# Layer with long convolution, attention, Fourier mixing, gated merge and experts

A Trainium2 kernel in Tile, and a series of changes to it. Each change is traced through the code, then its result is given.

The kernel projects a 512-token input, applies a short convolution to form six `uc` tiles, and builds a long-convolution filter that `long_conv` applies as matmuls against transform tables. Attention and Fourier branches follow, then gated branch sums, an output projection and a loop over experts fed by indirect DMA. Precise matmuls use `mm3`, three products of hi and lo parts that `split` makes with a copy on the ScalarE and a subtraction on another engine. Working tiles share slots by tag: 26 of tag `h` in `heap`, 11 of tag `m` and 8 of tag `y` in `mpool`, and two PSUM banks each for `mm`, `b` and `t`. Dependencies between engines come from the tile accesses, and a slot passes to the next tile of its tag after the last access of the earlier one.

## The inputs

The reference program's inputs, by name, type and shape:

~~~text
x: float32 [1, 512, 1024]
p: float32 [1, 1, 512, 256]
norm1_g: float32 [1, 1024]
w_in: float32 [1, 1024, 6304]
b_gate: float32 [1, 4096]
hy_conv_w: float32 [1, 3, 768]
hy_conv_b: float32 [1, 768]
hf_w1: float32 [1, 33, 64]
hf_b1: float32 [1, 64]
hf_freq: float32 [1, 2, 64]
hf_w2: float32 [1, 64, 64]
hf_b2: float32 [1, 64]
hf_w3: float32 [1, 64, 1024]
hy_skip: float32 [1, 2, 256]
q_norm_g: float32 [1, 256]
w_uq: float32 [1, 256, 384]
kv_norm_g: float32 [1, 128]
w_ukv: float32 [1, 128, 512]
rpb: float32 [1, 4, 15, 31]
w_br: float32 [1, 4, 256, 1024]
w_out: float32 [1, 1024, 1024]
norm2_g: float32 [1, 1024]
w_router: float32 [1, 1024, 16]
w_e_gate: float32 [1, 16, 1024, 1024]
w_e_up: float32 [1, 16, 1024, 1024]
w_e_down: float32 [1, 16, 1024, 1024]
norm3_g: float32 [1, 1024]
w_ple_gate: float32 [1, 1024, 1024]
w_ple_proj: float32 [1, 256, 1024]
final_g: float32 [1024]
~~~

## The kernel

This version passes the check below. Parts that the changes do not touch are left out, as marked.

~~~python
import math
from contextlib import ExitStack, contextmanager
import numpy as np
import concourse.bass as bass
from concourse import mybir
F32 = mybir.dt.float32
F32R = mybir.dt.float32r
I32 = mybir.dt.int32
U32 = mybir.dt.uint32
AF = mybir.ActivationFunctionType
ALU = mybir.AluOpType
AX = mybir.AxisListType
PSUM = bass.MemoryType.PSUM
DRAM = bass.MemoryType.DRAM
D = 1024
T = 512
R, C = 8, 64
NE, CAP = 16, 64
EPS = 1e-6
NEG = -1.0e30
TWO_PI_1 = 6.28125
TWO_PI_2 = float(np.float32(2 * math.pi - 6.28125))
TWO_PI_3 = float(np.float32(2 * math.pi - 6.28125 - float(np.float32(2 * math.pi - 6.28125))))
MAGIC = 12582912.0
PI_CLAMP = 3.1415925
TP = np.arange(T)
NAT = (TP % R) * C + TP // R
PAR = np.array([r * C + 2 * c2 + par for par in range(2) for c2 in range(32) for r in range(8)])
NW = 18
BIG = 10
HEAP = 26
MB = 11
EP = 9
NP = 14
LP = 100
FN = (2, 4)
XW = (0, 3)
SQP = (0, 2)
LB, LS, LC = 100, 0, 100
JOBS = {0: [("b", LB, 1), ("b", LB, 2)], 1: [("s", LS, 0), ("b", LB, 3)], 2: [("c", LC, 0)], 3: [("s", LS, 1)], 4: [("c", LC, 1)], 5: [("s", LS, 2)], 6: [("c", LC, 2)], 7: [("s", LS, 3)], 8: [("c", LC, 3)], 9: [("s", LS, 4)], 10: [("c", LC, 4)], 11: [("s", LS, 5)], 12: [("c", LC, 5)], 13: [("s", LS, 6)], }
KS = 4
SOLO = (14, 15)
TPOOL = 1
NB0 = 1
SM = {}
def _smalls_layout():
    off = 0
    for name, n in (("g1", 8), ("bg", 32), ("cw0", 6), ("cw1", 6), ("cw2", 6), ("cb", 6), ("sk", 4), ("qg", 2),
                    ("kg", 1), ("g3", 8), ("g2", 8), ("fr0", 1), ("fr1", 1), ("fb1", 1), ("fb2", 1)):
        SM[name] = (off, n)
        off += n
    return off
NSM = _smalls_layout()
def shape_constants():
# ... lines 55 to 78 left out
    c["c_rope"] = np.stack([np.tile(co, (4, 1)), np.tile(si, (4, 1))], axis=1)
# ... lines 80 to 102 left out
    c["c_nat"] = np.tile(NAT[None, :], (128, 1))
    return {k: np.ascontiguousarray(v, dtype=np.float32) for k, v in c.items()}
def layouts(inp):
# ... lines 106 to 136 left out
    def put(name, v):
        off, n = SM[name]
        v = np.asarray(v).reshape(n, -1).T
        sm[:v.shape[0], off:off + n] = v
# ... lines 141 to 150 left out
    put("fr0", a["hf_freq"][0, 0])
    put("fr1", a["hf_freq"][0, 1])
    put("fb1", a["hf_b1"][0])
    put("fb2", a["hf_b2"][0])
    o["sm"] = sm
    o["hf_w1"] = a["hf_w1"][0]
# ... lines 157 to 171 left out
def body(tc, nc, A, out, dbg=None, stop=None):
    with ExitStack() as ctx:
        _body(ctx, tc, nc, A, out, dbg or {}, stop)
def _body(ctx, tc, nc, A, out, dbg, stop):
    act, dve, pool, pe, sp = nc.scalar, nc.vector, nc.gpsimd, nc.tensor, nc.sync
    def tap(name, ap, idx=None):
        if name in dbg:
            sp.dma_start(dbg[name] if idx is None else dbg[name][idx], ap)
    p0 = ctx.enter_context(tc.tile_pool(name="p0", bufs=1))
    dram = ctx.enter_context(tc.tile_pool(name="dram", bufs=1, space=DRAM))
    psum = ctx.enter_context(tc.tile_pool(name="psum", bufs=1, space=PSUM))
    NBANK = {"mm": 2, "pj": 1, "y": 1, "b": 2, "t": 2}
    def ps(tag):
        return psum.tile([128, 512], F32, name=f"ps_{tag}", tag=tag, bufs=NBANK[tag])
    sm = p0.tile([128, NSM], F32, name="sm")
    act.dma_start(sm, A["sm"])
    ident = p0.tile([128, 128], F32, name="ident")
    ones = p0.tile([128, 1], F32, name="ones")
    dve.memset(ones, 1.0)
    rfil = p0.tile([128, 4], F32, name="rfil")
    tiny = ctx.enter_context(tc.tile_pool(name="tiny", bufs=1))
    rbs = p0.tile([128, 512], F32, name="rbs")
    def S(name, i=0):
        o, n = SM[name]
        return sm[:, o + i:o + i + 1]
    hbg = p0.tile([128, 32], F32, name="hbg")
    dve.tensor_scalar(hbg, sm[:, SM["bg"][0]:SM["bg"][0] + 32], 0.5, None, op0=ALU.mult)
    def small(n, tag, dt=F32, bufs=8):
        return tiny.tile([128, 16], dt, name=tag, tag=tag, bufs=bufs)[:, :n]
    def rows(ap, b):
        return bass.AP(tensor=ap.tensor, offset=ap.offset + b * 16 * D, ap=[[D, 16], [C * D, 8], [1, D]])
    def rstd(v, scale, out=None, tag="r"):
# ... lines 204 to 211 left out
        for it in range(3):
            dve.tensor_mul(t, y, y)
            dve.scalar_tensor_tensor(t, t, -0.5, ve, op0=ALU.mult, op1=ALU.mult)
            if it == 2:
                y2 = out if out is not None else small(n, tag + "o", bufs=2)
            else:
                y2 = y
            dve.scalar_tensor_tensor(y2, t, 1.5, y, op0=ALU.add, op1=ALU.mult)
            y = y2
        return y
    def row_bcast(r, tag="b"):
        p = ps(tag)
        for b in range(4):
            pe.matmul(p[:, b * 128:(b + 1) * 128], r[:, b:b + 1].to_broadcast([128, 128]), ident,
                      start=True, stop=True)
        return p
    ring = ctx.enter_context(tc.tile_pool(name="ring", bufs=6))
    mpool = ctx.enter_context(tc.tile_pool(name="mp", bufs=1))
    def MT(name, dt=F32):
        return mpool.tile([128, 512], dt, name=name, tag="m", bufs=MB)
    def YT(name, dt=F32R):
        return mpool.tile([128, 512], dt, name=name, tag="y", bufs=8)
    ctxL = ctx.enter_context(ExitStack())
    ctxR = ctx.enter_context(ExitStack())
    hpool = ctxL.enter_context(tc.tile_pool(name="hT", bufs=1))
    wsp = ctxL.enter_context(tc.tile_pool(name="wsplit", bufs=2))
    gp = ctxL.enter_context(tc.tile_pool(name="gp", bufs=1))
    rb = ctxL.enter_context(tc.tile_pool(name="rb", bufs=4))
    ctxB = ctxR.enter_context(ExitStack())
    pin = ctxB.enter_context(tc.tile_pool(name="pin", bufs=8, side="right"))
    heap = ctxB.enter_context(tc.tile_pool(name="heap", bufs=HEAP, side="right"))
    def H(name, dt=F32):
        return heap.tile([128, 512], dt, name=name, tag="h")
    def PIN(name):
        return pin.tile([128, 512], F32, name=name, tag="p")
    def U_():
        return gp.tile([128, 528], F32, name="U", tag="U", bufs=2)
    wq = {}
    def wload(key, src):
        t = ring.tile([128, 1024], F32, name="w", tag="w")
        sp.dma_start(t, src)
        wq[key] = t
    def wsplit(key):
        raw = wq.pop(key)
        hi = wsp.tile([128, 1024], F32R, name="whi", tag="whi")
        act.copy(hi, raw)
        lo = wsp.tile([128, 1024], F32R, name="wlo", tag="wlo")
        dve.tensor_sub(lo, raw, hi.bitcast(F32))
        return hi, lo
    def split(name, v, alloc=H, eng=dve):
        n, w = v.shape
        hi = (YT if name == "ht" else alloc)(name + "h", F32R)[0:n, 0:w]
        lo = (YT if name == "P" else MT if name == "M" else alloc)(name + "l", F32R)[0:n, 0:w]
        act.copy(hi, v)
        eng.tensor_sub(lo, v, hi.bitcast(F32))
        return hi, lo
    def mms(p, w, ws, m, ms, start, stop):
        mm3(p, w[0][:, ws], w[1][:, ws], m[0][:, ms], m[1][:, ms], start, stop)
    act.dma_start(ident, A["c_id"])
    zt = H("zt")
    act.dma_start(zt[0:33], A["c_z"])
    w1 = H("w1")
    act.dma_start(w1[0:33, 0:64], A["hf_w1"])
    act.dma_start(w1[0:64, 64:128], A["hf_w2"])
    hhi = [hpool.tile([128, 512], F32R, name=f"hhi{k}") for k in range(8)]
    hlo = [hpool.tile([128, 512], F32R, name=f"hlo{k}") for k in range(8)]
    xt_ = []
    for i in range(4):
        t = ring.tile([128, 1024], F32, name="w", tag="w")
        sp.dma_start(t.rearrange("p (k t) -> p k t", k=2), A["xT"][:, 2 * i:2 * i + 2])
        if i in XW:
# ... lines 283 to 293 left out
    for k in range(8):
        x = xt_[k // 2][:, (k % 2) * 512:(k % 2 + 1) * 512]
        s2 = H("sq")
        if k in SQP:
            pool.tensor_mul(s2, x, x)
        else:
            act.activation(s2, x, AF.Square)
        if sq is None:
            sq = s2
        else:
            dve.tensor_add(sq, sq, s2)
    w3 = [H("w3a"), H("w3b")]
    for o in range(2):
        sp.dma_start(w3[o][0:64], A["hf_w3"][:, o * 512:(o + 1) * 512])
    win = []
    for i in range(4):
        t = YT("win", F32)
        sp.dma_start(t, A["c_win"][:, i])
        win.append(t)
    wload(2, A["w_in"][2])
    ht = []
    for i in range(4):
        t = H("ht")
        sp.dma_start(t, A["c_ht"][i])
        ht.append(t)
    for m in range(3, 6):
        wload(m, A["w_in"][m])
    p = ps("t")
    for b in range(4):
        pe.matmul(p[:, b:b + 1], sq[:, b * 128:(b + 1) * 128], ones, start=True, stop=True)
    act.copy(rbs, row_bcast(rstd(p[:, 0:4], 1.0 / D)))
    def sin_layer(p, fr, fb):
        a = H("sa")[0:64]
        dve.tensor_scalar(a, p, S(fb)[0:64], S(fr)[0:64], op0=ALU.add, op1=ALU.mult)
        k = H("sk")[0:64]
        dve.tensor_scalar(k, a, 1.0 / (2 * math.pi), MAGIC, op0=ALU.mult, op1=ALU.add)
        dve.tensor_scalar(k, k, MAGIC, None, op0=ALU.subtract)
        for c in (TWO_PI_1, TWO_PI_2, TWO_PI_3):
            dve.scalar_tensor_tensor(a, k, -c, a, op0=ALU.mult, op1=ALU.add)
        dve.tensor_scalar(a, a, PI_CLAMP, -PI_CLAMP, op0=ALU.min, op1=ALU.max)
        act.activation(a, a, AF.Sin)
        return a
    def mm3(p, whi, wlo, mhi, mlo, start, stop):
        pe.matmul(p, whi, mhi, start=start, stop=False)
        pe.matmul(p, whi, mlo, start=False, stop=False)
        pe.matmul(p, wlo, mhi, start=False, stop=stop)
    def proj(whi, wlo):
        p = ps("mm")
        for k in range(8):
            s = slice(k * 128, (k + 1) * 128)
            mm3(p, whi[:, s], wlo[:, s], hhi[k], hlo[k], k == 0, k == 7)
        return p
    def proj_in(m, dst, view=None):
        p = proj(*(w01[m] if m < 2 else wsplit(m)))
        if view is None:
            dve.tensor_mul(dst, p, rbs)
        else:
            dve.tensor_mul(view(dst), p.rearrange("p (c a r) -> p a c r", a=2, r=8),
                           rbs.rearrange("p (c a r) -> p a c r", a=2, r=8))
    UC = []
    for m in range(6):
        U = U_()
# ... lines 356 to 360 left out
        t1 = H("c1")
        act.activation(t1, U[:, 8:520], AF.Identity, bias=S("cb", m), scale=S("cw1", m))
        dve.scalar_tensor_tensor(t1, U[:, 0:512], S("cw0", m), t1, op0=ALU.mult, op1=ALU.add)
        uc = H("uc")
        ov = uc.rearrange("p (a c r) -> p a c r", a=2, r=8)
        u2 = U[:, 16:528].rearrange("p (c a r) -> p a c r", a=2, r=8)
        t2 = t1.rearrange("p (c a r) -> p a c r", a=2, r=8)
        for par in range(2):
            dve.scalar_tensor_tensor(ov[:, par], u2[:, par], S("cw2", m), t2[:, par], op0=ALU.mult, op1=ALU.add)
        tap("uc", uc, m)
        UC.append(uc)
        if m == FN[0]:
            p = ps("b")
            pe.matmul(p[0:64], w1[0:33, 0:64], zt[0:33], start=True, stop=True)
            h1 = sin_layer(p[0:64], "fr0", "fb1")
        if m == FN[1]:
            p = ps("b")
            pe.matmul(p[0:64], w1[0:64, 64:128], h1, start=True, stop=True)
            h2 = sin_layer(p[0:64], "fr1", "fb2")
    ht = [split("ht", t) for t in ht]
    Pt, Mt = [], []
    prs = ps("t")
    for i in range(4):
        fb = []
        for o in range(2):
            p = ps("b")
            pe.matmul(p, h2[:, i * 128:(i + 1) * 128], w3[o][0:64], start=True, stop=True)
            f = H("fb")
            dve.tensor_mul(f, p, win[i])
            fb.append(f)
        P_, M_, Q_ = H("P"), H("M"), H("Q")
        for o in range(2):
            s = slice(o * 256, (o + 1) * 256)
            dve.tensor_add(P_[:, s], fb[o][:, 0:256], fb[o][:, 256:512])
            dve.tensor_sub(M_[:, s], fb[o][:, 0:256], fb[o][:, 256:512])
            act.activation(fb[o], fb[o], AF.Square)
            pool.tensor_add(Q_[:, s], fb[o][:, 0:256], fb[o][:, 256:512])
        Pt.append(split("P", P_, eng=dve))
        Mt.append(split("M", M_, eng=dve))
        for j in range(4):
            pe.matmul(prs[:, i * 4 + j:i * 4 + j + 1], Q_[:, j * 128:(j + 1) * 128], ones, start=True, stop=True)
    q4 = small(16, "q4", bufs=1)
    act.copy(q4, prs[:, 0:16])
    rq = small(4, "rq", bufs=1)
    dve.tensor_reduce(rq, q4.rearrange("p (i j) -> p j i", i=4), axis=AX.X, op=ALU.add)
    rstd(rq, 1.0, out=rfil)
    tap("rfil", rfil)
    KR, KI = [], []
    for fc in range(2):
        fs = slice(fc * 128, (fc + 1) * 128)
        fi = slice(256 + fc * 128, 256 + (fc + 1) * 128)
        for src, sl, dst in ((Pt, fs, KR), (Mt, fi, KI)):
            pr = []
            for par in (1, 0):
                p = ps("b")
                for j in range(2):
                    mms(p, ht[par * 2 + j], sl, src[par * 2 + j], slice(0, 512), j == 0, j == 1)
                if par:
                    od = H("od")
                    act.copy(od, p)
            kk = [MT("K0"), MT("K1")]
            dve.tensor_add(kk[0], p, od)
            dve.tensor_sub(kk[1], p, od)
            dst.append(kk)
    if stop == "filter":
        return
    hi_t = []
    for fc in range(2):
        r = []
        for tab in range(2):
            t = H("hi")
            sp.dma_start(t, A["c_hi"][fc, :, tab])
            r.append(t)
        hi_t.append(r)
    def long_conv(z, o):
        zt = []
        for par in range(2):
            p = ps("t")
            for j in range(2):
                for c in range(2):
                    pe.transpose(p[:, j * 256 + c * 128:j * 256 + (c + 1) * 128],
                                 z[c][:, par * 256 + j * 128:par * 256 + (j + 1) * 128], ident)
            zt.append(split("zt", p))
        Aq, Wq = [], []
        for fc in range(2):
            zz = []
            for tab in range(2):
                sl = slice(tab * 256 + fc * 128, tab * 256 + (fc + 1) * 128)
                p = ps("b")
                for par in range(2):
                    for j in range(2):
                        mms(p[:, par * 256:(par + 1) * 256], ht[par * 2 + j], sl, zt[par],
                            slice(j * 256, (j + 1) * 256), j == 0, j == 1)
                od = H("od")
                act.copy(od[:, 0:256], p[:, 256:512])
                q = H("ZZ")
                dve.tensor_add(q[:, 0:256], p[:, 0:256], od[:, 0:256])
                dve.tensor_sub(q[:, 256:512], p[:, 0:256], od[:, 0:256])
                zz.append(q)
            zr, zi = zz
            s = slice(o * 256, (o + 1) * 256)
            y, m1 = H("yy"), H("m1")
            for h in range(2):
                hs = slice(h * 256, (h + 1) * 256)
                kr, ki = KR[fc][h][:, s], KI[fc][h][:, s]
                dve.tensor_mul(y[:, hs], zr[:, hs], kr)
                dve.tensor_mul(m1[:, hs], zi[:, hs], ki)
                dve.tensor_mul(zr[:, hs], zr[:, hs], ki)
                dve.tensor_mul(zi[:, hs], zi[:, hs], kr)
            dve.tensor_sub(y, y, m1)
            dve.tensor_add(zr, zr, zi)
            a_, w_ = H("AA"), H("WW")
            for t, v in ((a_, y), (w_, zr)):
                dve.tensor_add(t[:, 0:256], v[:, 0:256], v[:, 256:512])
                dve.tensor_sub(t[:, 256:512], v[:, 0:256], v[:, 256:512])
            Aq.append(a_)
            Wq.append(w_)
        res = []
        for c in range(2):
            p = ps("b")
            for par in range(2):
                n = 0
                for fc in range(2):
                    for tab, src in ((0, Aq), (1, Wq)):
                        pe.matmul(p[:, par * 256:(par + 1) * 256],
                                  src[fc][:, par * 256 + c * 128:par * 256 + (c + 1) * 128],
                                  hi_t[fc][tab][:, par * 256:(par + 1) * 256], start=n == 0, stop=n == 3)
                        n += 1
            t = H("cv")
            act.activation(t, p, AF.Identity, bias=0.0, scale=rfil[:, o * 2 + c:o * 2 + c + 1])
            dve.scalar_tensor_tensor(t, z[c], S("sk", o * 2 + c), t, op0=ALU.mult, op1=ALU.add)
            res.append(t)
        return res
    Y = {}
    @contextmanager
    def later(n):
        c = tc.cur_priority
        tc.cur_priority = c + n
        yield
        if not n:
            return
        tc.cur_priority = c
    def put_y(n, c, t):
        if "y" in dbg:
            t2 = H("ytap")
            act.copy(t2, t)
            tap("y", t2, n * 2 + c)
        hi = YT("yh")
        act.copy(hi, t)
        lo = YT("yl")
        dve.tensor_sub(lo, t, hi.bitcast(F32))
        Y[n, c] = hi, lo
    z = UC[4:6]
    cv = long_conv(z, 0)
# ... lines 515 to 526 left out
    M = [MT(f"M{d}") for d in range(8)]
    first = [True] * 8
    def gates(n):
        wbr = []
        for d in range(8):
            wload(("g", n, d), A["w_in"][18 + n * 8 + d])
            t = rb.tile([128, 256], F32, name="wb", tag="wb")
            sp.dma_start(t, A["w_br"][n * 8 + d])
            wbr.append(t)
        for d in range(8):
            bh = rb.tile([128, 256], F32R, name="bh", tag="bh", bufs=2)
            act.copy(bh, wbr[d])
            bl = rb.tile([128, 256], F32R, name="bl", tag="bl", bufs=2)
            dve.tensor_sub(bl, wbr[d], bh.bitcast(F32))
            p = proj(*wsplit(("g", n, d)))
            g = gp.tile([128, 512], F32, name="sg", tag="sg", bufs=3)
# ... lines 543 to 548 left out
            if first[d]:
                dve.scalar_tensor_tensor(M[d], g, 1.0, q, op0=ALU.add, op1=ALU.mult)
                first[d] = False
            else:
                dve.scalar_tensor_tensor(g, g, 1.0, q, op0=ALU.add, op1=ALU.mult)
                dve.tensor_add(M[d], M[d], g)
# ... lines 555 to 564 left out
    BM = {}
    for typ, (m0, nk, mt, mo) in enumerate(((64, 192, 0, 0), (0, 256, 0, 192), (0, 192, 1, 0))):
        for pair in range(2):
            t = H("BM")
            for hh in range(2):
                pool.tensor_add(t[:, hh * nk:(hh + 1) * nk], rpb[pair][:, hh * 256 + m0:hh * 256 + m0 + nk],
                                mk[mt][:, mo:mo + nk])
            BM[typ, pair] = t
# ... lines 573 to 593 left out
    KB = ((0, 24, 0), (8, 32, 1), (24, 32, 1), (40, 24, 2))
    PIECES = (((0, 64, 0, 0), (64, 192, 1, 0)), ((0, 128, 1, 0), (128, 256, 2, 0)),
              ((0, 128, 2, 0), (128, 256, 3, 0)), ((0, 128, 3, 0), (128, 192, 0, 64)))
    for pair in range(2):
        py = ps("y")
        for b in range(4):
            k0, nkc, typ = KB[b]
            nk = nkc * 8
            if b % 2 == 0:
                pb = [ps("b"), ps("b")]
                for bb in (b, b + 1):
                    kk0, kn = KB[bb][0] * 8, KB[bb][1] * 8
                    for hh in range(2):
                        hs = slice(hh * 64, (hh + 1) * 64)
                        pe.matmul(pb[hh][:, (bb % 2) * 256:(bb % 2) * 256 + kn],
                                  na[pair][hs, bb * 128:(bb + 1) * 128],
                                  na[2 + pair][hs, kk0:kk0 + kn], start=True, stop=True)
            s = H("s")
            sv = s[:, 0:2 * nk].rearrange("p (h k) -> p h k", h=2)
# ... lines 613 to 650 left out
    for k in range(2):
        t = H("wuq")
        sp.dma_start(t, A["w_uq"][:, k])
        wuq.append(split("wuq", t))
    wukv = H("wukv")
    sp.dma_start(wukv, A["w_ukv"])
    wukv = split("wukv", wukv)
    cs_, sq_ = [], []
    for i in range(3):
# ... lines 660 to 666 left out
    for b in range(4):
        s = slice(b * 128, (b + 1) * 128)
        pe.matmul(p[:, b:b + 1], sq_[0][:, s], ones, start=True, stop=False)
        pe.matmul(p[:, b:b + 1], sq_[1][:, s], ones, start=False, stop=True)
        pe.matmul(p[:, 4 + b:5 + b], sq_[2][:, s], ones, start=True, stop=True)
    rq_ = rstd(p[:, 0:4], 1.0 / 256, tag="q")
    rk_ = rstd(p[:, 4:8], 1.0 / 128, tag="k")
    cn = []
    pq = row_bcast(rq_)
    for i in range(2):
        t = H("cn")
        dve.scalar_tensor_tensor(t, cs_[i], S("qg", i), pq, op0=ALU.mult, op1=ALU.mult)
        cn.append(split("cn", t))
    pk = row_bcast(rk_)
    t = H("cn")
    dve.scalar_tensor_tensor(t, cs_[2], S("kg"), pk, op0=ALU.mult, op1=ALU.mult)
    cn.append(split("cn", t))
    every = slice(0, 512)
    p = PIN("kpe")
# ... lines 686 to 695 left out
    for m in range(4):
        p = ps("b")
        for k in range(2):
            mms(p, wuq[k], slice(m * 128, (m + 1) * 128), cn[k], every, k == 0, k == 1)
        if m < 2:
            act.copy(qT[2 * m][0:64], p[0:64])
            act.copy(qT[2 * m + 1][0:64], p[64:128])
        else:
            t = H("qpe")
            dve.tensor_mul(t, p, rope[m - 2])
# ... lines 706 to 709 left out
    for m in range(2):
        p = ps("b")
        mms(p, wukv, slice(m * 128, (m + 1) * 128), cn[2], every, True, True)
        act.copy(kT[2 * m][0:64], p[0:64])
        act.copy(kT[2 * m + 1][0:64], p[64:128])
    V = [H("V0"), H("V1")]
    for i in range(2):
        p = ps("b")
        for j in range(2):
            b = 2 * i + j
            mms(p[:, j * 256:(j + 1) * 256], cn[2], slice(b * 128, (b + 1) * 128), wukv, slice(256, 512), True, True)
        act.copy(V[i], p)
    sc = 96.0 ** -0.5
    for pair in range(2):
        PT = {}
        for hh in range(2):
            h = 2 * pair + hh
            q_, k_ = split("qT", qT[h][0:96], eng=dve), split("kT", kT[h][0:96], eng=dve)
            Pq = []
            for b in range(4):
                p = ps("b")
                mms(p, q_, slice(b * 128, (b + 1) * 128), k_, slice(0, 512), True, True)
                mx = small(1, "mmx", bufs=4)
                dve.reduce_max(mx, p, axis=AX.X)
# ... lines 734 to 762 left out
    for i in range(4):
        t = H("ft")
        sp.dma_start(t, A["c_ft"][i])
        ft.append(split("ft", t))
    c64 = H("c64")
    sp.dma_start(c64[:, 0:256], A["c_c64"])
# ... lines 769 to 773 left out
    uk = []
    for par in range(2):
        p = ps("t")
        for j in range(2):
            for c in range(2):
                pe.transpose(p[:, j * 256 + c * 128:j * 256 + (c + 1) * 128],
                             ut[c][:, par * 256 + j * 128:par * 256 + (j + 1) * 128], ident)
        uk.append(split("uk", p))
    for c in range(2):
        e = [H("eC"), H("eS")]
        for par in range(2):
            p = ps("b")
            for j in range(2):
                mms(p, uk[par], slice(j * 256 + c * 128, j * 256 + (c + 1) * 128), ft[par * 2 + j], slice(0, 512),
                    j == 0, j == 1)
            act.copy(e[0][:, par * 256:(par + 1) * 256], p[:, 0:256])
            act.copy(e[1][:, par * 256:(par + 1) * 256], p[:, 256:512])
        p = ps("b")
        pe.matmul(p, c64[:, 0:128], e[0], start=True, stop=False)
        pe.matmul(p, c64[:, 128:256], e[1], start=False, stop=True)
        xo = H("xo")
        act.copy(xo[:, 0:256], p[:, 256:512])
# ... lines 796 to 803 left out
    xr = ctx.enter_context(tc.tile_pool(name="xr", bufs=1, side="right", reuse_waits="tile"))
    X = [xr.tile([128, D], F32, name=f"X{b}") for b in range(4)]
    nat = xr.tile([128, T], F32, name="nat")
    ia = xr.tile([128, 32], F32, name="ia")
    iap = xr.tile([128, 8], F32, name="iap")
    ii = xr.tile([128, 16], I32, name="ii")
    wr = xr.tile([128, 8, 16], F32, name="wr")
    wo = ctxR.enter_context(tc.tile_pool(name="wo", bufs=8, side="right", reuse_waits="tile"))
    def load_out(half):
        r_ = []
        for kp in range(4):
            wload("o", A["w_out"][half * 4 + kp])
            raw = wq.pop("o")
            for kk in range(2):
                r = raw[:, kk * 512:(kk + 1) * 512]
                hi = wo.tile([128, 512], F32R, name="woh", tag="woh")
                act.copy(hi, r)
                lo = wo.tile([128, 512], F32R, name="wol", tag="wol")
                dve.tensor_sub(lo, r, hi.bitcast(F32))
                r_.append((hi, lo))
        return r_
    gates(2)
# ... lines 826 to 832 left out
    xl = ctx.enter_context(tc.tile_pool(name="xl", bufs=1, reuse_waits="tile"))
    def XH(name, dt=F32):
        return xl.tile([128, 512], dt, name=name, tag="x", bufs=8)
    xT = [[XH("xT"), XH("xT")] for b in range(4)]
    xe = xl.tile([128, D], F32, name="xe")
    grow = xl.tile([128, D], F32, name="grow")
    same = xl.tile([128, 64], F32, name="same")
    one = xl.tile([128, 128], F32, name="one")
    e6 = [xl.tile([128, 64], F32, name=f"e6{i}") for i in range(2)]
    WG = [xl.tile([128, D], F32, name=f"WG{k}") for k in range(8)]
    zp = ctx.enter_context(tc.tile_pool(name="zp", bufs=5, reuse_waits="tile"))
    h2d = dram.tile([T, D], F32, name="h2d")
    ppd = dram.tile([T, D], F32, name="ppd")
    def ZT(name):
        return zp.tile([128, D], F32, name=name, tag="z")
    pT = ZT("pT")
    wpp = [ZT("wpp") for k in range(2)]
    def bcast_row(t, ap):
        act.dma_start(t, bass.AP(tensor=ap.tensor, offset=ap.offset, ap=[[0, 128], [1, D]]))
    MG = []
    for d in range(8):
        hi = YT(f"Mh{d}")
        act.activation(hi, M[d], AF.Copy, scale=0.5)
        lo = MT("Ml", F32R)
        dve.scalar_tensor_tensor(lo, M[d], 0.5, hi.bitcast(F32), op0=ALU.mult, op1=ALU.subtract)
        MG.append((hi, lo))
    wout.append(load_out(1))
    act.dma_start(wr, A["w_router"])
# ... lines 861 to 868 left out
    lgw = [xl.tile([128, 64], F32, name=f"lgw{i}") for i in range(2)]
# ... lines 870 to 875 left out
    def sumsq(t, acc, junk):
        act.activation(junk, t, AF.Square, accum_out=acc)
    def half_row(ap, b, h):
        r = rows(ap, b)
        return bass.AP(tensor=r.tensor, offset=r.offset + h * 512, ap=[*r.ap[:-1], [1, 512]])
    def project(b):
        for h in range(2):
            q = ps(("pj", "y")[h])
            for k in range(2):
                pe.matmul(q, pT[:, k * 512 + b * 128:k * 512 + (b + 1) * 128],
                          wpp[k][:, h * 512:(h + 1) * 512], start=k == 0, stop=k == 1)
            st = MT("st")
            act.activation(st, q, AF.Copy, scale=0.5)
            sp.dma_start(half_row(ppd[:], b, h), st)
# ... lines 890 to 933 left out
    big = ctx.enter_context(tc.tile_pool(name="big", bufs=BIG, side="right", reuse_waits="tile"))
# ... lines 935 to 960 left out
    pv = p[:, 0:32].rearrange("p (a e) -> p a e", a=2)
    pe.matmul(pv, one, tv[:, :, 1, :], start=True, stop=True)
    m = xe[:, 704:720]
    dve.tensor_tensor(m, tv[:, 1, 0], pv[:, 1], op=ALU.is_ge)
# ... lines 965 to 969 left out
    dve.tensor_copy(ii, ia[:, 0:16])
    for par in range(2):
        r = slice(par * 64, (par + 1) * 64)
        dve.tensor_copy(iap[r], ia[r, 0:16].rearrange("p (a b) -> p a b", b=2)[:, :, par])
    tap("ia", ia)
    for b in range(4):
        h2 = ZT("h2")
        dve.scalar_tensor_tensor(h2, X[b], r2[:, b:b + 1], grow, op0=ALU.mult, op1=ALU.mult)
        act.dma_start(rows(h2d[:], b), h2)
    Z = [ZT(f"Z{b}") for b in range(2)]
    dst = [small(1, f"dst{i}", bufs=1) for i in range(2)]
# ... lines 981 to 985 left out
    for k in range(8):
        sp.dma_start(WG[k], A["w_ple_gate"][k])
        act.activation(WG[k], WG[k], AF.Copy, scale=S("g3", k))
    def parts(hi, lo, v, eng=dve):
        act.copy(hi, v)
        eng.tensor_sub(lo, v, hi.bitcast(F32))
    def xparts(b):
        r_ = []
        for i in range(2):
            r_.append((MT("xTh", F32R), YT("xTl")))
            parts(*r_[i], xT[b][i], pool)
        return r_
    nsplit = 0
    def gsplit(k, h, eng=dve):
        nonlocal nsplit
        hi, lo = gh_[nsplit % 2], gl_[nsplit % 2]
        nsplit += 1
        parts(hi, lo, WG[k][:, h * 512:(h + 1) * 512], eng)
        return hi, lo
    def base(i):
        bp, h = divmod(i, 2)
        p = [ps("b"), ps("b")]
        for k in range(8):
            gh, gl = gsplit(k, h, pool)
            for j in range(2):
                hi, lo = xps[2 * bp + j][k // 4]
                t = slice((k % 4) * 128, (k % 4 + 1) * 128)
                mm3(p[j], hi[:, t], lo[:, t], gh, gl, k == 0, k == 7)
        for j in range(2):
            act.copy(Z[2 * bp + j][:, h * 512:(h + 1) * 512], p[j])
# ... lines 1016 to 1027 left out
    def wtile(src):
        nonlocal n_w
        n_w += 1
        if n_w % (BIG + 6) < 6:
            t = ring.tile([128, 1024], F32, name="w", tag="w")
        else:
            t = big.tile([128, 1024], F32, name="w2", tag="w2")
        if src is not None:
            sp.dma_start(t, src)
        return t
    ys = [MT("ys"), MT("ys")]
    sg = XH("sg")
    hd = XH("hd").rearrange("p (a b c) -> p a b c", a=4, b=2)
    xts = [XH("xt").rearrange("p (a b) -> p a b", a=8) for i in range(2)]
    rowsT = []
    def fetch(e):
        r = slice((e % 2) * 64, (e % 2 + 1) * 64)
        g = pool.indirect_dma_start(out=xe[r], out_offset=None, in_=h2d[:],
                                in_offset=bass.IndirectOffsetOnAxis(ap=ii[0:64, e:e + 1], axis=0))
        p = ps("t")
        for k in range(8):
            pe.transpose(p[:, k * 64:(k + 1) * 64], xe[r, k * 128:(k + 1) * 128], ident[r, r])
        act.copy(xts[e % 2].rearrange("p a b -> p (a b)"), p)
        return g
# ... lines 1052 to 1068 left out
    def paired(y, lt, w, k0=0, k1=8):
        for k in range(k0, k1):
            for h in range(2):
                pe.matmul(y[h * 64:(h + 1) * 64], lt[:, k % 4, k // 4, :], w[k][:, h * 512:(h + 1) * 512],
                          start=k == 0, stop=k == 7)
    def down(e, wd):
# ... lines 1075 to 1083 left out
        for h in range(2):
            hs = slice(h * 64, (h + 1) * 64)
            act.activation(ys[h][r], y[hs], AF.Copy, scale=ia[hs, 16 + e:17 + e])
    def scatter(s_, hi, lo, add):
        for b in range(4):
            for h in range(2):
                p = ps("b")
                t = s_[:, b * 128:(b + 1) * 128]
                pe.matmul(p, t, hi[h], start=True, stop=False)
                pe.matmul(p, t, lo[h], start=False, stop=True)
                s = slice(h * 512, (h + 1) * 512)
                dve.tensor_add(add[b][:, s], add[b][:, s], p)
    def spread(j):
        sel = MT("sel", F32R)
        dve.tensor_scalar(sel, nat, iap[:, j:j + 1], None, op0=ALU.is_equal)
        yh, yl = [[MT("yh", F32R) for h in range(2)] for i in range(2)]
        yTh, yTl = [[YT("yT") for h in range(2)] for i in range(2)]
        for h in range(2):
            parts(yh[h], yl[h], ys[h])
# ... lines 1103 to 1108 left out
    def correct():
        sel, yTh, yTl = rowsT.pop(0)
        ch, cl = [[MT("ch", F32R) for h in range(2)] for i in range(2)]
        for h in range(2):
            c = ps("pj")
            for k in range(8):
                gh, gl = gsplit(k, h)
                t = slice((k % 4) * 128, (k % 4 + 1) * 128)
                mm3(c, yTh[k // 4][:, t], yTl[k // 4][:, t], gh, gl, k == 0, k == 7)
            parts(ch[h], cl[h], c)
        scatter(sel, ch, cl, Z)
    def embed():
        for b in range(4):
            for h in range(2):
                pool.dma_start(pp[b][h], half_row(ppd[:], b, h))
        for i in range(2):
            pool.indirect_dma_start(out=ppg[i], out_offset=None, in_=ppd[:].rearrange("t (h d) -> (t h) d", h=2),
                                    in_offset=bass.IndirectOffsetOnAxis(ap=dsti[i], axis=0))
        for i in range(2):
# ... lines 1128 to 1131 left out
        for i, e in enumerate(SOLO):
            v = p[:, i * 64:(i + 1) * 64]
            pe.matmul(v, ia[0:64, e:e + 1].to_broadcast([64, 128]), ident[0:64, 0:64], start=True, stop=True)
            dve.tensor_scalar(e6[i], v, iap[:, 6:7], None, op0=ALU.is_equal)
        dve.tensor_scalar(same, p[:, 64:128], ia[:, 14:15], None, op0=ALU.is_equal)
# ... lines 1137 to 1152 left out
    def spread_rows(m, y, t):
        q = ps("b")
        for h in range(2):
            pe.matmul(q[h * 64:(h + 1) * 64], m[h], y[h], start=True, stop=True)
        dve.tensor_add(t, t, q)
    def row_rstd(v, tag, junk):
        a = small(1, tag + "a", bufs=2)
        sumsq(v, a, junk)
        q = ps("t")
        pe.matmul(q[:, 0:1], one, a, start=True, stop=True)
        return rstd(q[:, 0:1], 1.0 / D, tag=tag)
    def finish_start(x_, xgT, junk):
        p = ps("t")
        for k in range(4):
            pe.transpose(p[:, k * 128:(k + 1) * 128], x_[:, k * 128:(k + 1) * 128], ident)
        act.copy(xgT, p)
        r = row_rstd(x_, "u", junk)
        dve.tensor_scalar(r, r, 0.5, None, op0=ALU.mult)
        return r
    def finish_gate(c, xgT, k0, k1):
        paired(c, xgT.rearrange("p (a b c) -> p a b c", a=4, b=2), WG, k0, k1)
    def finish_end(i, x_, c, r, zg, junk):
        act.activation(zg, c, AF.Tanh, scale=r)
        dve.scalar_tensor_tensor(zg, zg, 1.0, ppg[i], op0=ALU.add, op1=ALU.mult)
        dve.tensor_add(x_, x_, zg)
        r = row_rstd(x_, "w", junk)
        dve.scalar_tensor_tensor(x_, x_, r, fin, op0=ALU.mult, op1=ALU.mult)
    fetch(0)
    for e in range(NP):
        wd = up(e)
        g = fetch(e + 1)
        if e == NP - 1:
            xg = [MT("xg") for i in range(2)]
            gather()
        down(e, wd)
        for job, n, a_ in JOBS.get(e, ()):
            with later(n):
                {"b": base, "s": spread, "c": lambda j: correct()}[job](a_)
        if e == EP:
            pp = [[YT("PP", F32) for i in range(2)] for b in range(2)] + [
                [t[:, 0:512], t[:, 512:1024]] for t in (grow, pp3)]
            ppg = [rbs, MT("ppg")]
# ... lines 1195 to 1256 left out
_OUT = "out_0_dram"
def kernel(**inputs):
# ... lines 1259 to 1263 left out
    for name, v in layouts(inputs).items():
        key = f"in_{name}_dram"
        arrays[key] = v
        aps[name] = nc.dram_tensor(key, v.shape, mybir.dt.from_np(v.dtype), kind="ExternalInput").ap()
    out = nc.dram_tensor(_OUT, (T, D), F32, kind="ExternalOutput").ap()
# ... lines 1269 to 1273 left out
~~~

## The check

Each version is built for the chip and then run in the instruction-level simulator with its race detector on. The run must end, and the outputs must be finite and agree with the reference within bounds. A version can fail by a data race (a PSUM bank conflict among them), a semaphore race, a deadlock, NaN or inf, wrong values, a read of memory that it has not written, or a refusal by the build. The simulator fills memory that was never written with NaN and refuses most reads of bytes that still belong to an earlier tile. Tile gives a tile its slot at its first write; tiles of one tag take their slots in the order in which the code first writes them, while other ready work may be reordered; a deadlock over slots is found when the kernel is built.

## Change 1, to the kernel above

~~~diff
--- before.py
+++ after.py
@@ -260,8 +260,8 @@
         return hi, lo
     def split(name, v, alloc=H, eng=dve):
         n, w = v.shape
-        hi = (YT if name == "ht" else alloc)(name + "h", F32R)[0:n, 0:w]
-        lo = (YT if name == "P" else MT if name == "M" else alloc)(name + "l", F32R)[0:n, 0:w]
+        hi = alloc(name + "h", F32R)[0:n, 0:w]
+        lo = alloc(name + "l", F32R)[0:n, 0:w]
         act.copy(hi, v)
         eng.tensor_sub(lo, v, hi.bitcast(F32))
         return hi, lo
@@ -313,7 +313,7 @@
     wload(2, A["w_in"][2])
     ht = []
     for i in range(4):
-        t = H("ht")
+        t = YT("ht", F32)
         sp.dma_start(t, A["c_ht"][i])
         ht.append(t)
     for m in range(3, 6):
@@ -376,15 +376,15 @@
         if m == FN[1]:
             p = ps("b")
             pe.matmul(p[0:64], w1[0:64, 64:128], h1, start=True, stop=True)
-            h2 = sin_layer(p[0:64], "fr1", "fb2")
-    ht = [split("ht", t) for t in ht]
+            h2 = split("h2", sin_layer(p[0:64], "fr1", "fb2"))
+            w3 = [split("w3", w3[o][0:64]) for o in range(2)]
     Pt, Mt = [], []
     prs = ps("t")
     for i in range(4):
         fb = []
         for o in range(2):
             p = ps("b")
-            pe.matmul(p, h2[:, i * 128:(i + 1) * 128], w3[o][0:64], start=True, stop=True)
+            mms(p, h2, slice(i * 128, (i + 1) * 128), w3[o], slice(0, 512), True, True)
             f = H("fb")
             dve.tensor_mul(f, p, win[i])
             fb.append(f)
@@ -395,8 +395,8 @@
             dve.tensor_sub(M_[:, s], fb[o][:, 0:256], fb[o][:, 256:512])
             act.activation(fb[o], fb[o], AF.Square)
             pool.tensor_add(Q_[:, s], fb[o][:, 0:256], fb[o][:, 256:512])
-        Pt.append(split("P", P_, eng=dve))
-        Mt.append(split("M", M_, eng=dve))
+        Pt.append(P_)
+        Mt.append(M_)
         for j in range(4):
             pe.matmul(prs[:, i * 4 + j:i * 4 + j + 1], Q_[:, j * 128:(j + 1) * 128], ones, start=True, stop=True)
     q4 = small(16, "q4", bufs=1)
@@ -414,7 +414,7 @@
             for par in (1, 0):
                 p = ps("b")
                 for j in range(2):
-                    mms(p, ht[par * 2 + j], sl, src[par * 2 + j], slice(0, 512), j == 0, j == 1)
+                    pe.matmul(p, ht[par * 2 + j][:, sl], src[par * 2 + j], start=j == 0, stop=j == 1)
                 if par:
                     od = H("od")
                     act.copy(od, p)
@@ -430,7 +430,7 @@
         for tab in range(2):
             t = H("hi")
             sp.dma_start(t, A["c_hi"][fc, :, tab])
-            r.append(t)
+            r.append(split("hi", t, eng=pool))
         hi_t.append(r)
     def long_conv(z, o):
         zt = []
@@ -440,7 +440,9 @@
                 for c in range(2):
                     pe.transpose(p[:, j * 256 + c * 128:j * 256 + (c + 1) * 128],
                                  z[c][:, par * 256 + j * 128:par * 256 + (j + 1) * 128], ident)
-            zt.append(split("zt", p))
+            t = H("zt")
+            act.copy(t, p)
+            zt.append(t)
         Aq, Wq = [], []
         for fc in range(2):
             zz = []
@@ -449,8 +451,8 @@
                 p = ps("b")
                 for par in range(2):
                     for j in range(2):
-                        mms(p[:, par * 256:(par + 1) * 256], ht[par * 2 + j], sl, zt[par],
-                            slice(j * 256, (j + 1) * 256), j == 0, j == 1)
+                        pe.matmul(p[:, par * 256:(par + 1) * 256], ht[par * 2 + j][:, sl],
+                                  zt[par][:, j * 256:(j + 1) * 256], start=j == 0, stop=j == 1)
                 od = H("od")
                 act.copy(od[:, 0:256], p[:, 256:512])
                 q = H("ZZ")
@@ -473,8 +475,8 @@
             for t, v in ((a_, y), (w_, zr)):
                 dve.tensor_add(t[:, 0:256], v[:, 0:256], v[:, 256:512])
                 dve.tensor_sub(t[:, 256:512], v[:, 0:256], v[:, 256:512])
-            Aq.append(a_)
-            Wq.append(w_)
+            Aq.append(split("A", a_, eng=dve))
+            Wq.append(split("W", w_, eng=dve))
         res = []
         for c in range(2):
             p = ps("b")
@@ -482,9 +484,9 @@
                 n = 0
                 for fc in range(2):
                     for tab, src in ((0, Aq), (1, Wq)):
-                        pe.matmul(p[:, par * 256:(par + 1) * 256],
-                                  src[fc][:, par * 256 + c * 128:par * 256 + (c + 1) * 128],
-                                  hi_t[fc][tab][:, par * 256:(par + 1) * 256], start=n == 0, stop=n == 3)
+                        mms(p[:, par * 256:(par + 1) * 256],
+                            src[fc], slice(par * 256 + c * 128, par * 256 + (c + 1) * 128),
+                            hi_t[fc][tab], slice(par * 256, (par + 1) * 256), n == 0, n == 3)
                         n += 1
             t = H("cv")
             act.activation(t, p, AF.Identity, bias=0.0, scale=rfil[:, o * 2 + c:o * 2 + c + 1])
~~~

The change takes the hi/lo split away from `ht`, `P_`, `M_` and `zt`, gives it to `h2`, `w3`, the `hi` tables and `a_`/`w_`, and loads raw `ht` into tag `y`. Two things are to be checked: whether the 26 slots of tag `h` cover every tile live together in `long_conv`, and whether the 8 slots of tag `y` serve `win` and `ht` until their last readers.

In `cv = long_conv(z, 0)`, tag `h` holds six `uc` tiles and eight `hi_t` parts; each raw `hi` goes once its split has read it. Two `zt` make 16, and the first `fc` pass leaves four parts of `a_` and `w_`: 20. The second pass adds two `ZZ` and two `od`: 24. Its matmuls release `zt`, and the `od` go after their readers. Then 18 plus two `ZZ`, `yy`, `m1`, `AA` and `WW` is 24; 18 plus `AA`, `WW` and four new parts is 24; 22 plus two `cv` is 24. All stay within 26, and so would the call with `o` = 1 even with a `z` of two more tiles beside all six `uc`.

Tag `y` takes four `win` and four `ht`, exactly 8, and `split` no longer draws from it here. Each `win[i]` ends at its two `dve.tensor_mul(f, p, win[i])`, which need `b` and `h` slots; iteration 2 uses 12 + 4 + 2 + 3 = 21 of `h`, and iteration 3 releases `h2` and `w3`. The readers of `ht` are matmuls into `ps("b")`. None waits for a `y` slot, so all eight slots come free for the later `YT` tiles.

Verdict: it passes the check.

Result: the version passed the check.

## Change 2, on top of change 1

~~~diff
--- before.py
+++ after.py
@@ -313,7 +313,7 @@
     wload(2, A["w_in"][2])
     ht = []
     for i in range(4):
-        t = YT("ht", F32)
+        t = H("ht")
         sp.dma_start(t, A["c_ht"][i])
         ht.append(t)
     for m in range(3, 6):
~~~

The change allocates the four raw `ht` tiles from `heap` under tag `h` instead of from `mpool` under tag `y`. Two things are to be checked: whether the filter loop's `fb`, `P_`, `M_` and `Q_` all get `h` slots while `ht`, `h2` and `w3` are held, and whether `long_conv` can place the `A` and `W` splits of its second `fc` pass beside `ht`, `hi_t` and `UC`.

At the filter loop, tag `h` holds six `uc`, four `ht`, the `h2` pair and two `w3` pairs: 16. Each iteration leaves `P_` and `M_`. Iteration 2 adds two `fb`, `P_`, `M_` and `Q_` to 16 + 4, which is 25 of 26. In iteration 3 the last products release `h2` and `w3`. The loop fits.

In `cv = long_conv(z, 0)`, `UC` keeps six, since `z` is read again for `cv` and `UC[0:4]` has no reader before the call. `hi_t` keeps eight, and `ht` four for the call with `o` = 1: 18. The first `fc` pass leaves four parts: 22. In the second, `AA` and `WW` make 24, and `Ah` and `Al` 26. `AA` is then released, and `Wh` refills that slot: 26.

`Wl` is the 27th. `eng.tensor_sub(lo, v, hi.bitcast(F32))` both writes it and is the last reader of `WW`, so `WW` cannot go first. The `A` and `W` parts and `hi_t` wait for the closing `mms`, which need `Wl`. The build deadlocks.

Verdict: it deadlocks.

Result: the version deadlocked.

~~~text
DeadlockException: Deadlock detected!
Tile bh_1666 (needed by I-1667, InstTensorCopy from kernel.py::540) is waiting for a slot of tag 'bh' (without tag= or offset=, a tile's tag is its name) of pool 'rb' (bufs=2); all of that tag's slots are held by bh_1578, bh_1622.
Tile wb_1572 (needed by I-1573, InstDMACopy from kernel.py::536) is waiting for a slot of tag 'wb' (without tag= or offset=, a tile's tag is its name) of pool 'rb' (bufs=4); all of that tag's slots are held by wb_1556, wb_1560, wb_1564, wb_1568.
[cut]
~~~

## Change 3, to the kernel above

~~~diff
--- before.py
+++ after.py
@@ -313,7 +313,7 @@
     wload(2, A["w_in"][2])
     ht = []
     for i in range(4):
-        t = H("ht")
+        t = YT("ht", F32)
         sp.dma_start(t, A["c_ht"][i])
         ht.append(t)
     for m in range(3, 6):
~~~

The change loads the four raw `ht` tables into `mpool` tiles of tag `y` instead of `heap` tiles, while `split` still draws their hi parts from tag `y`. Two things are to be checked: whether a `y` slot comes free before the first write of each `hth`, and whether the readers of `win` can run given the order in which `htl` and `f` take `h` slots.

Four `win` and then four raw `ht` are written into tag `y`: 8 tiles in 8 slots. `split("ht", t)` still takes its hi part from `YT`, so the first `hth` needs a ninth. A raw `ht` is last read by `act.copy(hi, v)` and `eng.tensor_sub(lo, v, hi.bitcast(F32))`, and the first of these writes `hth`. No raw `ht` can therefore be released before its `hth` has a slot; only `win` could give one.

The readers of `win[0]` are the two `dve.tensor_mul(f, p, win[i])` of iteration 0, and `f` is `H("fb")`. The line `ht = [split("ht", t) for t in ht]` stands before that loop, and its lo parts are tag `h` too. Tiles of one tag are first written in code order, so `f` comes after every `htl`, even with free `h` slots. The first `htl` is written by the subtraction that reads `hth`.

The circle is closed: `hth` waits for `win`, `win` for `f`, `f` for `htl`, and `htl` for `hth`. The build finds a deadlock.

Verdict: it deadlocks.

Result: the version deadlocked.

~~~text
DeadlockException: Deadlock detected!
Tile hth_497 (needed by I-499, InstTensorCopy from kernel.py::265) is waiting for a slot of tag 'y' of pool 'mp' (bufs=8); all of that tag's slots are held by ht_194, ht_196, ht_198, ht_200, win_184, win_186, win_188, win_190.
Tile bh_1678 (needed by I-1679, InstTensorCopy from kernel.py::538) is waiting for a slot of tag 'bh' (without tag= or offset=, a tile's tag is its name) of pool 'rb' (bufs=2); all of that tag's slots are held by bh_1590, bh_1634.
Tile wb_1584 (needed by I-1585, InstDMACopy from kernel.py::534) is waiting for a slot of tag 'wb' (without tag= or offset=, a tile's tag is its name) of pool 'rb' (bufs=4); all of that tag's slots are held by wb_1568, wb_1572, wb_1576, wb_1580.
[cut]
~~~

## Change 4, to the kernel above

~~~diff
--- before.py
+++ after.py
@@ -261,7 +261,7 @@
     def split(name, v, alloc=H, eng=dve):
         n, w = v.shape
         hi = (YT if name == "ht" else alloc)(name + "h", F32R)[0:n, 0:w]
-        lo = (YT if name == "P" else MT if name == "M" else alloc)(name + "l", F32R)[0:n, 0:w]
+        lo = alloc(name + "l", F32R)[0:n, 0:w]
         act.copy(hi, v)
         eng.tensor_sub(lo, v, hi.bitcast(F32))
         return hi, lo
@@ -376,7 +376,8 @@
         if m == FN[1]:
             p = ps("b")
             pe.matmul(p[0:64], w1[0:64, 64:128], h1, start=True, stop=True)
-            h2 = sin_layer(p[0:64], "fr1", "fb2")
+            h2 = split("h2", sin_layer(p[0:64], "fr1", "fb2"))
+            w3 = [split("w3", w3[o][0:64]) for o in range(2)]
     ht = [split("ht", t) for t in ht]
     Pt, Mt = [], []
     prs = ps("t")
@@ -384,7 +385,7 @@
         fb = []
         for o in range(2):
             p = ps("b")
-            pe.matmul(p, h2[:, i * 128:(i + 1) * 128], w3[o][0:64], start=True, stop=True)
+            mms(p, h2, slice(i * 128, (i + 1) * 128), w3[o], slice(0, 512), True, True)
             f = H("fb")
             dve.tensor_mul(f, p, win[i])
             fb.append(f)
~~~

The change draws every lo part in `split` from the caller's allocator, so those of `P_` and `M_` come from `heap`, and also splits `h2` and `w3` for a three-product matmul. Two things are to be checked: whether the filter loop's tiles of tag `h` fit in `HEAP` slots until `h2` and `w3` are released, and whether `od` gets a slot while the `Pt` and `Mt` pairs are live.

Tag `h` enters the loop with six `uc`, four `htl`, the `h2` pair and two `w3` pairs: 16. Each iteration now leaves four parts, `Ph`, `Pl`, `Mh` and `Ml`. After two iterations 24 are held, and the two `fb` of iteration 2 make 26. Writing them frees both `b` banks, so the products of iteration 3 run and release the six slots of `h2` and `w3`. Up to there the loop fits.

For `od`, the count is 6 + 4 + 16 = 26 with all pairs live, so it would be a 27th. That is a second fault, but `Q_` of iteration 3 precedes `od` in tag `h`.

Iteration 3 starts from 6 + 4 + 12 = 22. Two `fb`, `P_` and `M_` make 26, and `Q_` finds no slot. The `fb` wait for `pool.tensor_add(Q_[:, s]`; `P_` and `M_` wait for splits whose tiles follow `Q_`. The earlier pairs and `htl` are needed through `fc` = 1, behind groups that read `src[3]`, which this iteration must produce. Nothing is released, and the build deadlocks.

Verdict: it deadlocks.

Result: the version deadlocked.

~~~text
DeadlockException: Deadlock detected!
Tile bh_1706 (needed by I-1707, InstTensorCopy from kernel.py::539) is waiting for a slot of tag 'bh' (without tag= or offset=, a tile's tag is its name) of pool 'rb' (bufs=2); all of that tag's slots are held by bh_1618, bh_1662.
Tile wb_1612 (needed by I-1613, InstDMACopy from kernel.py::535) is waiting for a slot of tag 'wb' (without tag= or offset=, a tile's tag is its name) of pool 'rb' (bufs=4); all of that tag's slots are held by wb_1596, wb_1600, wb_1604, wb_1608.
Tile ps_t_782 (needed by I-783, InstMatmult from kernel.py::442) is waiting for a slot of tag 't' of pool 'psum' (bufs=2); all of that tag's slots are held by ps_t_525, ps_t_773.
[cut]
~~~

## Change 5, to the kernel above

~~~diff
--- before.py
+++ after.py
@@ -376,15 +376,16 @@
         if m == FN[1]:
             p = ps("b")
             pe.matmul(p[0:64], w1[0:64, 64:128], h1, start=True, stop=True)
-            h2 = sin_layer(p[0:64], "fr1", "fb2")
-    ht = [split("ht", t) for t in ht]
+            h2 = split("h2", sin_layer(p[0:64], "fr1", "fb2"))
+            w3 = [split("w3", w3[o][0:64]) for o in range(2)]
+    ht = [(*split("ht", t), t) for t in ht]
     Pt, Mt = [], []
     prs = ps("t")
     for i in range(4):
         fb = []
         for o in range(2):
             p = ps("b")
-            pe.matmul(p, h2[:, i * 128:(i + 1) * 128], w3[o][0:64], start=True, stop=True)
+            mms(p, h2, slice(i * 128, (i + 1) * 128), w3[o], slice(0, 512), True, True)
             f = H("fb")
             dve.tensor_mul(f, p, win[i])
             fb.append(f)
@@ -395,8 +396,8 @@
             dve.tensor_sub(M_[:, s], fb[o][:, 0:256], fb[o][:, 256:512])
             act.activation(fb[o], fb[o], AF.Square)
             pool.tensor_add(Q_[:, s], fb[o][:, 0:256], fb[o][:, 256:512])
-        Pt.append(split("P", P_, eng=dve))
-        Mt.append(split("M", M_, eng=dve))
+        Pt.append(P_)
+        Mt.append(M_)
         for j in range(4):
             pe.matmul(prs[:, i * 4 + j:i * 4 + j + 1], Q_[:, j * 128:(j + 1) * 128], ones, start=True, stop=True)
     q4 = small(16, "q4", bufs=1)
@@ -414,7 +415,7 @@
             for par in (1, 0):
                 p = ps("b")
                 for j in range(2):
-                    mms(p, ht[par * 2 + j], sl, src[par * 2 + j], slice(0, 512), j == 0, j == 1)
+                    pe.matmul(p, ht[par * 2 + j][2][:, sl], src[par * 2 + j], start=j == 0, stop=j == 1)
                 if par:
                     od = H("od")
                     act.copy(od, p)
~~~

The change splits `h2` and `w3`, leaves `P_` and `M_` unsplit, and keeps each raw `ht` beside its hi and lo parts for the `KR`/`KI` matmuls. Two things are to be checked: whether each `ht` tuple hands `long_conv` and the `KR`/`KI` loop the parts they index, and whether tag `h` has slots for each iteration's `fb`, `P_`, `M_` and `Q_` beside the tiles still held.

`(*split("ht", t), t)` yields hi, lo and raw at indices 0, 1 and 2. `mms` reads `w[0]` and `w[1]`, so `long_conv` gets hi and lo, and the `KR`/`KI` matmuls read `ht[par * 2 + j][2][:, sl]`, the raw table. The indexing is right. It also keeps each raw `ht` alive after its split.

Tag `h` then enters the filter loop with six `uc`, four raw `ht`, four `htl`, the `h2` pair and two `w3` pairs: 20. Iteration 0 peaks at 25 and leaves `P_` and `M_`: 22. In iteration 1 two `fb`, `P_` and `M_` make 26. `Q_` is the 27th.

The `fb` are released only after `pool.tensor_add(Q_[:, s]` reads them. The products of iteration 2 fill both `b` banks, but their `f` follow `Q_` in tag `h`, so the banks stay taken. Iteration 3, the last reader of `h2` and `w3`, gets no bank. `P_`, `M_` and raw `ht` wait for the `KR`/`KI` loop, whose `b` tiles come later still, and `htl` for `long_conv`. No slot returns, and the build deadlocks.

Verdict: it deadlocks.

Result: the version deadlocked.

~~~text
DeadlockException: Deadlock detected!
Tile bh_1642 (needed by I-1643, InstTensorCopy from kernel.py::539) is waiting for a slot of tag 'bh' (without tag= or offset=, a tile's tag is its name) of pool 'rb' (bufs=2); all of that tag's slots are held by bh_1554, bh_1598.
Tile wb_1548 (needed by I-1549, InstDMACopy from kernel.py::535) is waiting for a slot of tag 'wb' (without tag= or offset=, a tile's tag is its name) of pool 'rb' (bufs=4); all of that tag's slots are held by wb_1532, wb_1536, wb_1540, wb_1544.
Tile ps_t_718 (needed by I-719, InstMatmult from kernel.py::442) is waiting for a slot of tag 't' of pool 'psum' (bufs=2); all of that tag's slots are held by ps_t_525, ps_t_709.
[cut]
~~~
